# Sample-token input staging: a 128-partition load, its transposes, and the sum of squares behind its first RMS norm

A Trainium2 kernel in raw Bass, reviewed for correctness before it was run.

## The reference

~~~python
import jax, jax.numpy as jnp
from jax import lax
import numpy as np
D_MODEL = 1024
BATCH = 1
SEQ = 512
DEPTH = 1
DEC_BATCH = 1
DEC_SEQ = 32
PAST_LEN = 1024
CHUNK = 64
D_MIX = D_MODEL
D_MLSTM = D_MIX // 2
D_RET = D_MIX - D_MLSTM
H_M = 4
H_R = 4
DH_M = D_MLSTM // H_M
DH_R = D_RET // H_R
D_FF = ((8 * D_MODEL // 3 + 255) // 256) * 256
D_IN = 4 * D_MLSTM + 4 * D_RET + 2 * H_M
ROPE_BASE = 10000.0
EPS = 1e-6
GN_EPS = 1e-5
LOG_GAMMA = np.log(1.0 - 2.0 ** (-5.0 - np.arange(H_R))).astype(np.float32)
kernel_name = "hymba_mlstm_retention_macaron_stream_step"
def rms_norm(x, g):
    xf = x.astype(jnp.float32)
    y = xf * lax.rsqrt(jnp.mean(xf * xf, axis=-1, keepdims=True) + EPS)
    return (y * g.astype(jnp.float32)).astype(x.dtype)
def swiglu(x, wg, wu, wd):
    return (jax.nn.silu(x @ wg) * (x @ wu)) @ wd
def heads(a, n_heads):
    b, s, _ = a.shape
    return a.reshape(b, s, n_heads, -1).transpose(0, 2, 1, 3)
def head_group_norm(h, g):
    mu = jnp.mean(h, axis=-1, keepdims=True)
    var = jnp.mean(jnp.square(h - mu), axis=-1, keepdims=True)
    hn = (h - mu) * lax.rsqrt(var + GN_EPS)
    b, nh, s, d = h.shape
    return hn.transpose(0, 2, 1, 3).reshape(b, s, nh * d) * g.astype(jnp.float32)
def rope(x, pos):
    half = x.shape[-1] // 2
    inv = ROPE_BASE ** (-jnp.arange(half, dtype=jnp.float32) / half)
    ang = pos.astype(jnp.float32)[:, None] * inv[None, :]
    cos, sin = jnp.cos(ang), jnp.sin(ang)
    x1, x2 = x[..., :half], x[..., half:]
    return jnp.concatenate([x1 * cos - x2 * sin, x1 * sin + x2 * cos], axis=-1)
def mlstm_chunk(carry, inp):
    C, n, m = carry
    q, k, v, ig, lf = inp
    L = q.shape[2]
    b = jnp.cumsum(lf, axis=-1)
    causal = jnp.tril(jnp.ones((L, L), dtype=bool))
    logw = jnp.where(causal, b[..., :, None] - b[..., None, :] + ig[..., None, :], -jnp.inf)
    log_prev = b + m[..., None]
    m_t = jnp.maximum(log_prev, jnp.max(logw, axis=-1))
    w = jnp.exp(logw - m_t[..., None])
    a = jnp.exp(log_prev - m_t)
    s = jnp.einsum('bhtd,bhsd->bhts', q, k) * w
    num = a[..., None] * jnp.einsum('bhtd,bhde->bhte', q, C) + jnp.einsum('bhts,bhse->bhte', s, v)
    den = a * jnp.einsum('bhtd,bhd->bht', q, n) + jnp.sum(s, axis=-1)
    h = num / jnp.maximum(jnp.abs(den), jnp.exp(-m_t))[..., None]
    m_last = m_t[..., -1]
    w_last = jnp.exp(b[..., -1:] - b + ig - m_last[..., None])
    a_last = jnp.exp(b[..., -1] + m - m_last)
    C_new = a_last[..., None, None] * C + jnp.einsum('bhs,bhsd,bhse->bhde', w_last, k, v)
    n_new = a_last[..., None] * n + jnp.einsum('bhs,bhsd->bhd', w_last, k)
    return (C_new, n_new, m_last), h
def retention_chunk(R, inp):
    q, k, v = inp
    L = q.shape[2]
    lg = jnp.asarray(LOG_GAMMA)
    idx = jnp.arange(L, dtype=jnp.float32)
    diff = idx[:, None] - idx[None, :]
    decay = jnp.where(diff >= 0, jnp.exp(lg[:, None, None] * jnp.maximum(diff, 0.0)), 0.0)
    scores = jnp.einsum('bhtd,bhsd->bhts', q, k) * decay
    inner = jnp.einsum('bhts,bhse->bhte', scores, v)
    cross = jnp.exp(lg[:, None] * (idx + 1.0))
    out = inner + cross[:, :, None] * jnp.einsum('bhtd,bhde->bhte', q, R)
    tail = jnp.exp(lg[:, None] * (L - 1.0 - idx))
    R_new = jnp.exp(lg * L)[:, None, None] * R + jnp.einsum('hs,bhsd,bhse->bhde', tail, k, v)
    return R_new, out
def chunked_scan(step, state, seqs, L):
    def to_blocks(a):
        bsz, nh, s = a.shape[:3]
        return jnp.moveaxis(a.reshape(bsz, nh, s // L, L, *a.shape[3:]), 2, 0)
    state, out = lax.scan(step, state, tuple(to_blocks(a) for a in seqs))
    out = jnp.moveaxis(out, 0, 2)
    bsz, nh, nc, l, d = out.shape
    return state, out.reshape(bsz, nh, nc * l, d)
def hybrid_mixer(hn, pos, C, n, m, R, w_in, b_gates, g_gn_mlstm, g_gn_ret, w_out):
    f32 = jnp.float32
    S = hn.shape[1]
    L = min(CHUNK, S)
    proj = jnp.einsum('bsd,de->bse', hn, w_in).astype(f32)
    sizes = [D_MLSTM] * 4 + [D_RET] * 4 + [H_M, H_M]
    offs = np.cumsum(sizes)[:-1].tolist()
    mq, mk, mv, mo, rq, rk, rv, rg, i_pre, f_pre = jnp.split(proj, offs, axis=-1)
    bg = b_gates.astype(f32)
    q = heads(mq, H_M)
    k = heads(mk, H_M) * (DH_M ** -0.5)
    v = heads(mv, H_M)
    ig = jnp.transpose(i_pre + bg[:H_M], (0, 2, 1))
    lf = jnp.transpose(jax.nn.log_sigmoid(f_pre + bg[H_M:]), (0, 2, 1))
    (C_new, n_new, m_new), h_m = chunked_scan(mlstm_chunk, (C, n, m), (q, k, v, ig, lf), L)
    y_m = jax.nn.sigmoid(mo) * head_group_norm(h_m, g_gn_mlstm)
    qr = rope(heads(rq, H_R), pos)
    kr = rope(heads(rk, H_R), pos) * (DH_R ** -0.5)
    vr = heads(rv, H_R)
    R_new, h_r = chunked_scan(retention_chunk, R, (qr, kr, vr), L)
    y_r = jax.nn.silu(rg) * head_group_norm(h_r, g_gn_ret)
    y = jnp.concatenate([y_m, y_r], axis=-1).astype(hn.dtype) @ w_out
    return y, (C_new, n_new, m_new, R_new)
def trunk_layer(x, pos, C, n, m, R, g_ffn1, w_ffn1_gate, w_ffn1_up, w_ffn1_down, g_mix, w_in, b_gates,
                g_gn_mlstm, g_gn_ret, w_out, g_ffn2, w_ffn2_gate, w_ffn2_up, w_ffn2_down):
    x = x + 0.5 * swiglu(rms_norm(x, g_ffn1), w_ffn1_gate, w_ffn1_up, w_ffn1_down)
    y, st = hybrid_mixer(rms_norm(x, g_mix), pos, C, n, m, R, w_in, b_gates, g_gn_mlstm, g_gn_ret, w_out)
    x = x + y
    x = x + 0.5 * swiglu(rms_norm(x, g_ffn2), w_ffn2_gate, w_ffn2_up, w_ffn2_down)
    return x, st
def setup_inputs(seed: int = 0) -> dict:
    key = jax.random.key(seed)
    ks = jax.random.split(key, 24)
    nrm = jax.random.normal
    gain = lambda k, d: 1.0 + 0.02 * nrm(k, (DEPTH, d), jnp.float32)
    b_gates = jnp.concatenate([
        0.1 * nrm(ks[10], (DEPTH, H_M), jnp.float32),
        jnp.linspace(3.0, 6.0, H_M, dtype=jnp.float32)[None, :] + 0.1 * nrm(ks[11], (DEPTH, H_M), jnp.float32)], axis=-1)
    return {
        "x_prompt": nrm(ks[0], (BATCH, SEQ, D_MODEL), jnp.float32),
        "x_sample": nrm(ks[1], (DEC_BATCH, DEC_SEQ, D_MODEL), jnp.float32),
        "state_mlstm_C": 0.1 * nrm(ks[2], (DEPTH, DEC_BATCH, H_M, DH_M, DH_M), jnp.float32),
        "state_mlstm_n": 0.1 * nrm(ks[3], (DEPTH, DEC_BATCH, H_M, DH_M), jnp.float32),
        "state_mlstm_m": 0.5 * nrm(ks[4], (DEPTH, DEC_BATCH, H_M), jnp.float32),
        "state_ret_R": 0.1 * nrm(ks[5], (DEPTH, DEC_BATCH, H_R, DH_R, DH_R), jnp.float32),
        "g_ffn1": gain(ks[6], D_MODEL),
        "w_ffn1_gate": nrm(ks[7], (DEPTH, D_MODEL, D_FF), jnp.float32) * D_MODEL ** -0.5,
        "w_ffn1_up": nrm(ks[8], (DEPTH, D_MODEL, D_FF), jnp.float32) * D_MODEL ** -0.5,
        "w_ffn1_down": nrm(ks[9], (DEPTH, D_FF, D_MODEL), jnp.float32) * D_FF ** -0.5,
        "g_mix": gain(ks[12], D_MODEL),
        "w_in": nrm(ks[13], (DEPTH, D_MODEL, D_IN), jnp.float32) * D_MODEL ** -0.5,
        "b_gates": b_gates,
        "g_gn_mlstm": gain(ks[14], D_MLSTM),
        "g_gn_ret": gain(ks[15], D_RET),
        "w_out": nrm(ks[16], (DEPTH, D_MIX, D_MODEL), jnp.float32) * D_MIX ** -0.5,
        "g_ffn2": gain(ks[17], D_MODEL),
        "w_ffn2_gate": nrm(ks[18], (DEPTH, D_MODEL, D_FF), jnp.float32) * D_MODEL ** -0.5,
        "w_ffn2_up": nrm(ks[19], (DEPTH, D_MODEL, D_FF), jnp.float32) * D_MODEL ** -0.5,
        "w_ffn2_down": nrm(ks[20], (DEPTH, D_FF, D_MODEL), jnp.float32) * D_FF ** -0.5,
        "g_final": 1.0 + 0.02 * nrm(ks[21], (D_MODEL,), jnp.float32),
    }
def reference(x_prompt, x_sample, state_mlstm_C, state_mlstm_n, state_mlstm_m, state_ret_R,
              g_ffn1, w_ffn1_gate, w_ffn1_up, w_ffn1_down, g_mix, w_in, b_gates, g_gn_mlstm, g_gn_ret,
              w_out, g_ffn2, w_ffn2_gate, w_ffn2_up, w_ffn2_down, g_final):
    f32 = jnp.float32
    Bp, Sp = x_prompt.shape[0], x_prompt.shape[1]
    pos_p = jnp.arange(Sp)
    pos_s = PAST_LEN + jnp.arange(x_sample.shape[1])
    hp, hs = x_prompt, x_sample
    new_p, new_s = [], []
    for l in range(DEPTH):
        w = (g_ffn1[l], w_ffn1_gate[l], w_ffn1_up[l], w_ffn1_down[l], g_mix[l], w_in[l], b_gates[l],
             g_gn_mlstm[l], g_gn_ret[l], w_out[l], g_ffn2[l], w_ffn2_gate[l], w_ffn2_up[l], w_ffn2_down[l])
        hp, sp = trunk_layer(hp, pos_p,
                             jnp.zeros((Bp, H_M, DH_M, DH_M), f32), jnp.zeros((Bp, H_M, DH_M), f32),
                             jnp.zeros((Bp, H_M), f32), jnp.zeros((Bp, H_R, DH_R, DH_R), f32), *w)
        hs, ss = trunk_layer(hs, pos_s,
                             state_mlstm_C[l].astype(f32), state_mlstm_n[l].astype(f32),
                             state_mlstm_m[l].astype(f32), state_ret_R[l].astype(f32), *w)
        new_p.append(sp)
        new_s.append(ss)
    y_prompt = rms_norm(hp, g_final)
    y_sample = rms_norm(hs, g_final)
    C_p = jnp.stack([s[0] for s in new_p])
    n_p = jnp.stack([s[1] for s in new_p])
    m_p = jnp.stack([s[2] for s in new_p])
    R_p = jnp.stack([s[3] for s in new_p])
    C_s = jnp.stack([s[0] for s in new_s])
    n_s = jnp.stack([s[1] for s in new_s])
    m_s = jnp.stack([s[2] for s in new_s])
    R_s = jnp.stack([s[3] for s in new_s])
    return (y_prompt, y_sample, C_p, n_p, m_p, R_p, C_s, n_s, m_s, R_s)
_drawn_inputs = setup_inputs
def setup_inputs(seed=0):
    import zlib
    import numpy as np
    out = dict(_drawn_inputs(seed))
    spreads = {}
    factors = {'g_ffn1': 3.336, 'g_gn_mlstm': 8.0, 'g_gn_ret': 7.545, 'g_ffn2': 8.0, 'g_final': 2.743}
    for name, (base, spread) in spreads.items():
        noise = np.random.default_rng([zlib.crc32(name.encode()), seed]).standard_normal(out[name].shape)
        drawn = base * np.exp(spread * noise) if base else spread * noise
        out[name] = __import__('jax').numpy.asarray(drawn.astype(out[name].dtype))
    for name, factor in factors.items():
        out[name] = (out[name] * factor).astype(out[name].dtype)
    return out
~~~

## The kernel before

This version passed the check below.

Parts that the change does not touch are left out, as marked.

~~~python
from contextlib import ExitStack
import numpy as np
import concourse.bass as bass
from concourse import mybir
ALU = mybir.AluOpType
ACT = mybir.ActivationFunctionType
F32 = mybir.dt.float32
F32R = mybir.dt.float32r
P = 128
H = 4
EPS = 1e-6
GN_EPS = 1e-5
PAST_LEN = 1024
ROPE_BASE = 10000.0
LOG_GAMMA = np.log(1.0 - 2.0 ** (-5.0 - np.arange(H))).astype(np.float32)
def shape_tables(tp, ts):
    t = tp + ts
    half = P // 2
    inv = (np.float32(ROPE_BASE) ** (-np.arange(half, dtype=np.float32) / half)).astype(np.float32)
    pos = np.concatenate([np.arange(tp), PAST_LEN + np.arange(ts)]).astype(np.float32)
    ang = inv[:, None] * pos[None, :]
    cos = np.cos(ang).astype(np.float32)
# ... lines 23 to 34 left out
def hybrid_trunk_step(nc, x_prompt, x_sample, state_mlstm_C, state_mlstm_n, state_mlstm_m, state_ret_R,
# ... lines 36 to 39 left out
    TP, D = x_prompt.shape[1], x_prompt.shape[2]
    TS = x_sample.shape[1]
    T = TP + TS
    TH = T // 2
    DT = D // P
    F = w_ffn1_gate.shape[2]
    FT = F // P
    NC = TP // P
    CH = [slice(c * P, (c + 1) * P) for c in range(NC)] + [slice(TP, T)]
    V1 = P + 1
    assert D == 8 * P and T % 2 == 0 and TH <= 512 and TP == 512 and TS == 32
    STD = 4
    PAIRS = (range(0, 8), range(8, 18))
    FC, F0 = (12, FT - 12), (0, 12)
    DOWN_K = [[(0, 6), (6, 12)], [(0, 5), (5, FT - 12)]]
    UNITS_F, TILES_F = 2 * STD + 4 * DT, 2 * STD + 2 * DT
    U_F1 = 0
    U_GATE = U_F1 + UNITS_F
    U_IN = U_GATE + 1
    U_OUT = U_IN + 8 * H
    U_F2 = U_OUT + DT
    U_END = U_F2 + UNITS_F
    U_STD = (U_F1, U_F2)
    U_DOWN = [[u + 2 * STD + 2 * DT * c for c in range(2)] for u in U_STD]
    X_ORDER = (0, 1, NC, 2, 3)
    X_PIECES = [(c, half) for c in X_ORDER for half in ((0, 1) if c < NC else (0,))]
    X_BY_ACT = (2, 1)
    X_BY_DVE = [piece for piece in X_PIECES if piece != X_BY_ACT]
    LAST_CHUNKS = [(2, 3, NC), (0, 1)]
    LAST_COLS = [slice(2 * P, T), slice(0, 2 * P)]
    DVE_COLS, ACT_COLS = slice(0, 5 * P), slice(5 * P, D)
    RAW = 4
    T_F1 = 0
    T_GATE = T_F1 + TILES_F
    T_IN = T_GATE + 1
    T_OUT = T_IN + 8 * H
    T_F2 = T_OUT + DT
    T_STD = (T_F1, T_F2)
    T_DOWN = [[t + 2 * STD + DT * c for c in range(2)] for t in T_STD]
# ... lines 79 to 90 left out
    NP = 18
    KH = DT // 2
    BLOCKS = 7
    BANK = (0, 1, 0, 2, 0, 1, 0)
    OPENS = (0, 1, 3)
    NEGATED = (2, 6)
    KEPT = (0, 1, 2, 4)
# ... lines 98 to 103 left out
    with ExitStack() as ctx:
# ... lines 105 to 109 left out
        def sem(name):
            return ctx.enter_context(nc.semaphore(name))
# ... lines 112 to 131 left out
        y_tok = sb("y_tok", [P, NC + 1, D])
        x_gain = sb("x_gain", [P, 2, T])
        rms_tok = sb("rms_tok", [P, 2, NC + 1])
        rms_bias = sb("rms_bias", [P, NC + 1])
        assert at["next"] <= xg_end
        at["next"] = stage_region = xg_end
        x_tok = sb("x_tok", [P, NC + 1, D])
        gain_rows = sb("gain_rows", [5 * DT, P])
        x_squared = sb("x_squared", [P, D])
        x_sums = sb("x_sums", [P, NC + 1])
        x_rstd = sb("x_rstd", [P, NC + 1])
        minus_half = sb("minus_half", [P, NC + 1])
        at["next"] = stage_region
        h_region = at["next"]
        h_hi = sb("h_hi", [P, FC[0], T], F32R)
        h_lo = sb("h_lo", [P, FC[0], T], F32R)
        gate_n = sq
        h_f = sb("h_f", [P, T])
        x_op_hi = sb("x_op_hi", [P, 3, KH, TH], F32R)
        x_op_lo = sb("x_op_lo", [P, 3, KH, TH], F32R)
        w_src = sb("w_src", [P, BLOCKS - 1, KH, P])
        kept_region = at["next"]
        kept = sb("kept", [P, 2, 4, TH])
        pair_gate = sq, rstd
        pair_h = h_f, sq_sum
# ... lines 157 to 159 left out
        gate_r = sb("gate_r", [P, T])
        assert at["next"] <= ffn_end
        at["next"] = xg_region
        x_late_hi = sb("x_late_hi", [P, 4, KH, TH], F32R)
        x_late_lo = sb("x_late_lo", [P, 4, KH, TH], F32R)
        assert at["next"] <= xg_end
        at["next"] = h_region + STD * T * 4
        x_hat = sb("x_hat", [P, DT, T])
        assert at["next"] <= h_region + FC[0] * T * 4
        at["next"] = h_region + (FC[0] + STD) * T * 4
        x_sum = sb("x_sum", [P, 4, KH, TH])
# ... lines 171 to 222 left out
        I_ROW, F_ROW, E_ROW, LF_ROW, M_ROW = range(5)
        B_ROW, BM_ROW = F_ROW, E_ROW
        M_PREV, M_OUT = 4, 9
        ACT_CHUNKS = (NC - 1, NC)
        COS, SIN, DECAY, CROSS = 0, T, 2 * T, 2 * T + H * P
        TAIL, TAIL_S = CROSS + H * P, CROSS + H * P + H
        row_copy = nc.dram_tensor("row_copy", (H, T), F32, kind="Internal").ap()
        dense = [ctx.enter_context(nc.psum_tensor(f"dense{n}", [P, 2, 512], F32)) for n in range(2)]
        X = ctx.enter_context(nc.psum_tensor("core_banks", [P, 4, 512], F32))
# ... lines 232 to 243 left out
        SLOT = (3, 1, 2, 0)
# ... lines 245 to 268 left out
        X_NEEDS = (4, 9, 10, 8, 11, 12, 8)
# ... lines 270 to 273 left out
        def split_cols(ap):
            return ap.rearrange("p (a b) -> p a b", a=2)
        x_loaded = [sem(f"x_loaded{c}") for c in range(NC + 1)]
        x_end_loaded = sem("x_end_loaded")
        gains_loaded = sem("gains_loaded")
# ... lines 279 to 285 left out
        w_loaded = [sem(f"w_loaded{n}") for n in range(RAW)]
        gates_loaded = sem("gates_loaded")
        gate_slots_zeroed = sem("gate_slots_zeroed")
        w_hi_ready = sem("w_hi_ready")
        w_lo_ready = sem("w_lo_ready")
        unit_done = sem("unit_done")
        x_moved = sem("x_moved")
        x_taken = sem("x_taken")
        x_taken_act = sem("x_taken_act")
        x_summed = sem("x_summed")
        x_mean_ready = sem("x_mean_ready")
        x_rstd_ready = sem("x_rstd_ready")
        evicted = sem("evicted")
        sq_ready = sem("sq_ready")
        sq_added = sem("sq_added")
        xg_hi_ready = sem("xg_hi_ready")
        xg_lo_ready = sem("xg_lo_ready")
        norm_sums = sem("norm_sums")
        norm_root = sem("norm_root")
        rstd_ready = sem("rstd_ready")
        silu_ready = sem("silu_ready")
        silu_scaled = sem("silu_scaled")
        h_hi_ready = sem("h_hi_ready")
        h_lo_ready = sem("h_lo_ready")
        table_loaded = sem("table_loaded")
# ... lines 311 to 376 left out
        def chained(eng, s):
            count = [0]
            def link(ins):
                count[0] += 1
                ins.then_inc(s, 1)
                eng.wait_ge(s, count[0])
            return link
        def w_rows(w):
            return w[0].rearrange("(k p) n -> p k n", p=P)
        block = ctx.enter_context(nc.Block())
        @block.sync
        def _(sp):
            def load_x(c):
                if c == NC - 1:
                    sp.dma_start(x_tok[:, c, 0:D // 2], x_prompt[0, CH[c], 0:D // 2]).then_inc(x_loaded[c], 16)
                    sp.dma_start(x_tok[:, c, D // 2:D], x_prompt[0, CH[c], D // 2:D]).then_inc(x_end_loaded, 16)
                elif c < NC:
                    sp.dma_start(x_tok[:, c, :], x_prompt[0, CH[c], :]).then_inc(x_loaded[c], 16)
                else:
                    sp.dma_start(x_tok[0:TS, c, :], x_sample[0, :, :]).then_inc(x_loaded[c], 16)
            load_x(0)
            load_x(1)
            load_x(NC)
            load_x(2)
            def load_quarter(u, q):
                k = slice(q * DT // 4, (q + 1) * DT // 4)
                sp.dma_start(w_raw[:, u, k, :], w_rows((w_ffn1_gate, w_ffn1_up)[u])[:, k, 0:P]).then_inc(quarter_loaded[u][q], 16)
            load_quarter(0, 0)
            load_x(3)
            load_quarter(1, 0)
            load_quarter(0, 1)
            load_quarter(1, 1)
# ... lines 409 to 433 left out
            def load_down(n, c, u, w):
# ... lines 435 to 437 left out
                if u < RAW:
                    P_ = pair_index(n, PAIRS[c][-1])
# ... lines 440 to 484 left out
            for c in (2, 3, NC, 0, 1):
                sp.wait_ge(y_done[c], 1 if c >= 2 else 2)
                if c < NC:
                    sp.dma_start(y_prompt[0, CH[c], :], y_tok[:, c, :]).then_inc(stored, 16)
                else:
                    sp.dma_start(y_sample[0, :, :], y_tok[0:TS, c, :]).then_inc(stored, 16)
            sp.wait_ge(stored, 16 * (stores + NC + 1))
        @block.tensor
        def _(pe):
            KEEP_WARM = 8
            WARM_UP = 8
# ... lines 496 to 516 left out
            SUMS_K = (5, 5, 6)
            xg = (lambda kt: xg_hi[:, kt, :]), (lambda kt: xg_lo[:, kt, :])
            h_halves = (lambda kt: h_hi[:, kt, :]), (lambda kt: h_lo[:, kt, :])
            def tile_free(t, i=0, step=0):
                if t < 2:
                    pe.wait_ge(x_taken, len(X_BY_DVE) - 2 * (1 - t))
                    pe.wait_ge(x_taken_act, 1)
                    return
# ... lines 525 to 574 left out
            def plain(n, norm):
                for u in range(2 * STD):
# ... lines 577 to 596 left out
                    else:
                        product(s, bank_of(t), *xg, range(DT), True, True).then_inc(unit_done, 1)
            def pair(n, c, p):
                e, P_ = p % 2, pair_index(n, p)
                Q = P_ // 2
# ... lines 602 to 653 left out
            def turn_out(i, j):
# ... lines 655 to 658 left out
                for c in range(NC):
                    nc.tensor.transpose(X[:, b, CH[c]], x_gain[:, j % 2, CH[c]], ident[:, :])
                nc.tensor.transpose(X[0:TS, b + 1, 0:P], x_gain[:, j % 2, TP:T], ident[:, :]).then_inc(out_turned, 1)
            def last_tile(s, t):
                split = DOWN_K[1][1][0]
# ... lines 664 to 687 left out
            def turn_last(part):
# ... lines 689 to 691 left out
                for c in LAST_CHUNKS[part]:
                    out = X[:, 2, CH[c]] if c < NC else X[0:TS, 3, 0:P]
                    last = nc.tensor.transpose(out, x_gain[:, j % 2, CH[c]], ident[:, :])
                last.then_inc(out_turned, 1)
            def sum_last(part):
# ... lines 697 to 702 left out
            def turn_dummies(n):
                for _ in range(n):
                    nc.tensor.transpose(X[:, 1, 0:P], ident[:, :], ident[:, :])
            pe.wait_ge(ones_ready, 1)
            for _ in range(WARM_UP):
                nc.tensor.matmul(X[:, 1, 0:P], ones[:, :], ones[:, :], start=True, stop=True)
            pe.wait_ge(consts_ready, 2)
            for c, half in X_PIECES:
                if (c, half) == (2, 0):
                    pe.wait_ge(gains_loaded, 16 * 6)
                    nc.tensor.transpose(X[:, 3, 0:5 * DT], gain_rows[:, :], ident[0:5 * DT, 0:5 * DT]).then_inc(gains_moved, 1)
                pe.wait_ge(x_end_loaded if (c, half) == (NC - 1, 1) else x_loaded[c], 16)
                if c == NC:
                    for j in range(DT):
                        last = nc.tensor.transpose(X[:, 2, j * TS:(j + 1) * TS], x_tok[0:TS, c, j * P:(j + 1) * P],
                                                   ident[0:TS, 0:TS])
                else:
                    if c >= 2:
                        pe.wait_ge(x_taken, X_BY_DVE.index((c - 2, half)) + 1)
                    for k in range(DT // 2):
                        j = half * DT // 2 + k
                        last = nc.tensor.transpose(dense[c % 2][:, half, k * P:(k + 1) * P], x_tok[:, c, j * P:(j + 1) * P],
                                                   ident[:, :])
                last.then_inc(x_moved, 1)
            turn_dummies(KEEP_WARM)
            ffn(0, 0)
            def p(h, what, cols):
                return projected(h, what)[:, cols]
            def step_scores(h):
                if h >= H:
                    pe.wait_ge(rotated, 2 * (h - H) + 2)
                pe.wait_ge(evicted, T_IN + 4 * h + 3)
                if h:
                    pe.wait_ge(normed, h)
                    pe.wait_ge(normed_act, h)
                else:
                    pe.wait_ge(past_ready, 1)
                if h:
                    pe.wait_ge(y_ready, h)
                for c in range(NC):
                    nc.tensor.transpose(X[:, 0, CH[c]], p(h, 1, CH[c]), ident[:, :])
                for c in range(NC):
                    nc.tensor.transpose(X[:, 1, CH[c]], p(h, 2, CH[c]), ident[:, :])
                nc.tensor.transpose(X[:, 2, 0:P], sample_block(h, 1), ident[:, :])
                nc.tensor.transpose(X[:, 2, P:2 * P], sample_block(h, 2), ident[:, :])
                for c in range(NC):
                    nc.tensor.matmul(X[:, 3, CH[c]], p(h, 1, CH[c]), p(h, 0, CH[c]), start=True, stop=True)
                nc.tensor.matmul(X[:, 2, 2 * P:2 * P + TS], sample_block(h, 1), p(h, 0, CH[NC]),
                                 start=True, stop=True).then_inc(scores_done, 1)
            def step_updates(h):
                pe.wait_ge(scores_weighted, h + 1)
# ... lines 754 to 773 left out
            def step_turn(h):
# ... lines 775 to 777 left out
                for c in range(NC):
                    nc.tensor.transpose(flat[:, CH[c]], o_tok[:, c, :], ident[:, :])
                nc.tensor.transpose(flat[:, TP:TP + P], o_tok[:, NC, :], ident[:, :]).then_inc(turned, 1)
            def first_rows():
                pe.wait_ge(gate_cols_ready, 1)
# ... lines 783 to 799 left out
            norm_sums_of(1)
            gates_product(range(SUMS_K[1], DT), False, True).then_inc(unit_done, 1)
            for h in range(2 * H):
                for u in range(4):
# ... lines 804 to 806 left out
                    if h == 0 and u == 2:
                        product(s, bank_of(t), *xg, range(6), True, False)
                        gate_columns()
                        product(s, bank_of(t), *xg, range(6, DT), False, True).then_inc(unit_done, 1)
                    elif u == 3:
                        early = 1 if h else 3
# ... lines 813 to 815 left out
                        else:
                            first_rows()
                        product(s, bank_of(t), *xg, range(early, DT), False, True).then_inc(unit_done, 1)
                    else:
                        product(s, bank_of(t), *xg, range(DT), True, True).then_inc(unit_done, 1)
                    if u == 3:
                        step_scores(h)
# ... lines 823 to 839 left out
            for j in range(3):
                product(U_OUT + j, out_tile(j), y_hi, y_lo, [DT - 1], False, True).then_inc(unit_done, 1)
            for j in range(3, DT):
                pe.wait_ge(w_lo_ready, U_OUT + j + 1)
                if j < 5:
                    pe.wait_ge(evicted, T_OUT + j - 2)
                else:
                    tile_free(T_OUT + j)
                product(U_OUT + j, out_tile(j), y_hi, y_lo, range(DT), True, True).then_inc(unit_done, 1)
            ffn(1, 2)
        @block.scalar
        def _(act):
# ... lines 852 to 871 left out
            def square(j, norm):
                act.wait_ge(sq_added, DT * (norm - 1) + j)
                nc.scalar.activation(sq[:, :], xT[:, j, :], ACT.Square).then_inc(sq_ready, 1)
            def normed_hi(i, j, t, g, step):
                if t is not None:
# ... lines 877 to 887 left out
            def ffn(n, norm):
                plain(n, norm)
                for c in range(2):
# ... lines 891 to 896 left out
                    Q = pair_index(n, PAIRS[c][-1]) // 2
# ... lines 898 to 925 left out
            def copy_product(n, p, o):
                e, P_ = p % 2, pair_index(n, p)
                act.wait_ge(product_done, BLOCKS * P_ + o + 1)
                nc.scalar.activation(kept[:, e, KEPT.index(o), :], pair_banks(e)[BANK[o]], ACT.Copy).then_inc(product_copied, 1)
            def pair_h_to_hi(c, p, Q, m):
                act.wait_ge(pair_h_made, 2 * Q + 2 - m)
# ... lines 932 to 941 left out
            def first_pair(n):
                Q = pair_index(n, 0) // 2
# ... lines 944 to 1052 left out
                nc.scalar.dma_start(gain_rows[n * DT:(n + 1) * DT, :], g[0].rearrange("(k p) -> k p", p=P)).then_inc(gains_loaded, 16)
            nc.scalar.dma_start(gain_rows[G_FINAL:G_FINAL + DT, :], g_final.rearrange("(k p) -> k p", p=P)).then_inc(gains_loaded, 16)
            nc.scalar.dma_start(gain_rows[G_GN:G_GN + H, :], g_gn_mlstm[0].rearrange("(k p) -> k p", p=P)).then_inc(gains_loaded, 16)
            nc.scalar.dma_start(gain_rows[G_GN + H:G_GN + 2 * H, :], g_gn_ret[0].rearrange("(k p) -> k p", p=P)).then_inc(gains_loaded, 16)
            act.wait_ge(consts_ready, 2)
            link(nc.scalar.activation(unused[:, :], eps[:, :], ACT.Square))
            def square_x(n, c):
                act.wait_ge(x_loaded[c], 16)
                if c == NC - 1:
                    act.wait_ge(x_end_loaded, 16)
                if n:
                    act.wait_ge(x_summed, n)
                r = P if c < NC else TS
                nc.scalar.activation(x_squared[0:r, :], x_tok[0:r, c, :], ACT.Square, accum_out=x_sums[0:r, c:c + 1])\
                    .then_inc(x_summed, 1)
            for n, c in enumerate(X_ORDER[:-2]):
                square_x(n, c)
            act.wait_ge(gains_moved, 1)
            nc.scalar.activation(gains[:, :], X[:, 3, 0:5 * DT], ACT.Copy).then_inc(gains_ready, 1)
            act.wait_ge(x_moved, X_PIECES.index(X_BY_ACT) + 1)
            c, half = X_BY_ACT
            a = half * DT // 2
            nc.scalar.activation(xT[:, a:a + DT // 2, CH[c]], dense[c % 2][:, half, :].rearrange("p (k d) -> p k d", d=P), ACT.Copy)\
                .then_inc(x_taken_act, 1)
            def quarter_to_hi(u, q):
                k = slice(q * DT // 4, (q + 1) * DT // 4)
# ... lines 1079 to 1081 left out
            for j in range(DT):
                act.wait_ge(x_taken, len(X_BY_DVE) - (j < DT // 2))
                if j == DT // 2:
                    act.wait_ge(x_taken_act, 1)
# ... lines 1086 to 1199 left out
        def _(dve):
# ... lines 1201 to 1230 left out
            def ffn(n, norm):
                plain(n, norm)
                for c in range(2):
# ... lines 1234 to 1240 left out
                    Q = pair_index(n, last) // 2
# ... lines 1242 to 1245 left out
            def sum_t2(n, p):
# ... lines 1247 to 1249 left out
                if P_ > 1:
                    dve.wait_ge(block_lo, BLOCKS * (P_ - 1))
                nc.vector.tensor_tensor(source(e, 2), source(e, 1), source(e, 5), ALU.add).then_inc(pair_summed, 1)
            def sum_t4(n, p):
                e, P_ = p % 2, pair_index(n, p)
                dve.wait_ge(block_lo, BLOCKS * P_ + 3)
                dve.wait_ge(block_loaded[e][3], 16 * (P_ // 2 + 1))
                nc.vector.tensor_tensor(source(e, 6), source(e, 2), source(e, 3), ALU.add).then_inc(pair_summed, 1)
            def block_to_lo(n, p, o):
                dve.wait_ge(block_hi, BLOCKS * pair_index(n, p) + o + 1)
# ... lines 1260 to 1287 left out
            def gate_first(n, p, Q):
                P_ = pair_index(n, p)
# ... lines 1290 to 1292 left out
                dve.wait_ge(product_copied, 4 * P_ + 1)
                nc.vector.tensor_tensor(pair_gate[0][:, 0:TH], pair_banks(0)[2], kept[:, 0, 0, :], ALU.add).then_inc(pair_gate_made, 1)
            def gate_second(n, p):
                dve.wait_ge(product_copied, 4 * pair_index(n, p) + 4)
                nc.vector.tensor_tensor(pair_gate[1][:, TH:T], kept[:, 0, 3, :], kept[:, 0, 1, :], ALU.add).then_inc(pair_gate_made, 1)
            def gate_third(n, p):
                dve.wait_ge(product_done, BLOCKS * pair_index(n, p) + 6)
                nc.vector.scalar_tensor_tensor(pair_gate[1][:, 0:TH], pair_banks(0)[1], -1.0, kept[:, 0, 2, :], ALU.mult, ALU.subtract)\
                    .then_inc(pair_gate_made, 1)
            def up_first(n, p):
                P_ = pair_index(n, p)
# ... lines 1304 to 1308 left out
                dve.wait_ge(product_copied, 4 * P_ + 1)
                nc.vector.tensor_tensor(pair_h[0][:, 0:TH], pair_banks(1)[2], kept[:, 1, 0, :], ALU.add).then_inc(pair_up_taken, 1)
            def up_first_gated(Q):
                dve.wait_ge(pair_up_taken, 2 * Q + 1)
# ... lines 1313 to 1335 left out
            def first_pair(n):
                Q = pair_index(n, 0) // 2
# ... lines 1338 to 1440 left out
            def down(n, c, norm):
                for j in range(DT):
# ... lines 1443 to 1470 left out
                    if norm or j:
                        dve.wait_ge(sq_added, DT * norm + j)
                    nc.vector.tensor_tensor(sq[:, :], xT[:, j, :], xT[:, j, :], ALU.mult).then_inc(sq_ready, 1)
                    if n == 0 and j == DT - 1:
                        dve.wait_ge(sq_ready, DT)
                        nc.vector.tensor_tensor(sq_sum[:, :], sq_sum[:, :], sq[:, :], ALU.add).then_inc(sq_added, 1)
                    if n == 0:
                        normed_lo(0, j, 1, G_MIX, 0)
                    elif j:
                        take_out(0, j - 1)
            def add_residual(s, unit_step, i, j, tile, factor, step):
                dve.wait_ge(unit_done, s + 1 + unit_step * i)
                x = split_cols(xT[:, j + step * i, :])
                nc.vector.scalar_tensor_tensor(x, halves(tile), factor, x, ALU.mult, ALU.add).then_inc(evicted, 1)
            def last_residual(part, tile):
                cols, j = LAST_COLS[part], DT - 1
                dve.wait_ge(last_part_done, part + 1)
                nc.vector.scalar_tensor_tensor(xT[:, j, cols], tile[:, part, 0:cols.stop - cols.start], 0.5, xT[:, j, cols],
                                               ALU.mult, ALU.add).then_inc(last_part_taken, 1)
                dve.wait_ge(last_part_taken, part + 1)
                dve.wait_ge(sq_added, DT * 3 - 1)
                nc.vector.tensor_tensor(sq[:, cols], xT[:, j, cols], xT[:, j, cols], ALU.mult).then_inc(sq_ready, 1)
                if part == 0:
                    dve.wait_ge(sq_ready, DT * 3)
                    nc.vector.tensor_tensor(sq[:, cols], sq[:, cols], sq_sum[:, cols], ALU.add).then_inc(last_summed, 1)
            def take_last(part):
                chunks, j = LAST_CHUNKS[part], DT - 1
# ... lines 1498 to 1511 left out
                n = P if c < NC else TS
                dve.wait_ge(final_rstd, part + 1)
                dve.wait_ge(out_taken, DT + part)
                nc.vector.tensor_scalar(y_tok[0:n, c, cols], y_tok[0:n, c, cols], rms_tok[0:n, 1, c:c + 1], None, ALU.mult)\
                    .then_inc(y_done[c], 1)
            for c, half in X_BY_DVE:
                dve.wait_ge(x_moved, X_PIECES.index((c, half)) + 1)
                if c < NC:
                    tiles = dense[c % 2][:, half, :].rearrange("p (k d) -> p k d", d=P)
                    a = half * DT // 2
                    nc.vector.tensor_copy(xT[:, a:a + DT // 2, CH[c]], tiles).then_inc(x_taken, 1)
                else:
                    tiles = X[:, 2, 0:DT * TS].rearrange("p (k d) -> p k d", d=TS)
                    nc.vector.tensor_copy(xT[:, :, CH[c]], tiles).then_inc(x_taken, 1)
            def quarter_to_lo(u, q):
                k = slice(q * DT // 4, (q + 1) * DT // 4)
                dve.wait_ge(quarter_hi[u], q + 1)
                nc.vector.tensor_tensor(w_lo[:, u, k, :], w_raw[:, u, k, :], w_hi[:, u, k, :].bitcast(F32), ALU.subtract)\
                    .then_inc(quarter_lo[u], 1)
            quarter_to_lo(0, 0)
            for j in range(DT):
                normed_lo(0, j, 0, G_FFN1, 0)
                if j == 0:
                    quarter_to_lo(1, 0)
                if j == 1:
                    quarter_to_lo(0, 1)
                    quarter_to_lo(1, 1)
                if j == 3:
                    for u in range(2):
                        dve.wait_ge(w_hi_ready, u + 1)
                        nc.vector.tensor_tensor(w_lo[:, u, DT // 2:DT, :], w_raw[:, u, DT // 2:DT, :],
                                                w_hi[:, u, DT // 2:DT, :].bitcast(F32), ALU.subtract).then_inc(w_lo_ready, 1)
            dve.wait_ge(x_summed, NC + 1)
            nc.vector.tensor_scalar(x_rstd[:, :], x_sums[:, :], 1.0 / D, EPS, ALU.mult, ALU.add).then_inc(x_mean_ready, 1)
            ffn(0, 0)
            def take(t, out, scale=None):
                if scale is None:
                    return nc.vector.tensor_tensor(split_cols(out), halves(bank_of(t)), split_cols(rstd[:, :]), ALU.mult)
                return nc.vector.scalar_tensor_tensor(split_cols(out), halves(bank_of(t)), scale, split_cols(rstd[:, :]),
                                                      ALU.mult, ALU.mult)
            def take_rotated(t, n):
                if n:
                    dve.wait_ge(rotated, n)
                else:
                    dve.wait_ge(tables_scaled, 1)
                tile = halves(bank_of(t))
# ... lines 1558 to 1562 left out
            def gate_rows_start():
# ... lines 1564 to 1574 left out
                nc.vector.scalar_tensor_tensor(rows[:, F_ROW, :], rows[:, F_ROW, :], row_small[:, 1:2], rows[:, LF_ROW, :],
                                               ALU.add, ALU.add).then_inc(gates_biased, 1)
                nc.vector.tensor_scalar(row_small[:, M_PREV:M_PREV + 1], row_small[:, 2:3], 0.0, None, ALU.mult)
                nc.vector.tensor_copy(row_small[:, M_PREV + NC:M_PREV + NC + 1], row_small[:, 2:3])
# ... lines 1579 to 1636 left out
            def step_norm(h):
# ... lines 1638 to 1656 left out
                if h < H:
                    link(nc.vector.reciprocal(inv, den))
                    link(nc.vector.tensor_tensor(var, mean_var[:, :, 1], inv, ALU.mult))
                    link(nc.vector.tensor_tensor(var, var, inv, ALU.mult))
                    nc.vector.tensor_scalar(var, var, GN_EPS, None, ALU.add).then_inc(var_ready, 1)
                    dve.wait_ge(root_ready, h + 1)
                    link(nc.vector.tensor_tensor(scale, root, inv, ALU.mult))
                else:
                    nc.vector.tensor_scalar(var, mean_var[:, :, 1], GN_EPS, None, ALU.add).then_inc(var_ready, 1)
                    dve.wait_ge(root_ready, h + 1)
                    link(nc.vector.tensor_copy(scale, root))
# ... lines 1668 to 1681 left out
            def step_arg(h):
# ... lines 1683 to 1690 left out
                nc.vector.tensor_tensor(grid(weights_arg[:, 0:TP]), grid(row), m, ALU.add)
                nc.vector.tensor_tensor(weights_arg[0:TS, TP:T], row_end, mask[0:TS, 0:TS], ALU.add).then_inc(arg_ready, 1)
            split_lo(0, U_IN + 1, 0)
            invert_root(1)
# ... lines 1695 to 1737 left out
                if j > 2:
                    add_residual(U_OUT + j, 0, 0, j, out_tile(j), 1.0, 0)
                normed_lo(0, j, 2, G_FFN2, 0)
            ffn(1, 2)
        @block.gpsimd
        def _(pool):
            link = chained(pool, pool_step)
            def triangle(ap, pattern, op, fill, base=0, mult=1):
                return nc.gpsimd.affine_select(out=ap, in_=ap, compare_op=op, fill=fill, base=base, pattern=pattern,
                                               channel_multiplier=mult)
            nc.gpsimd.memset(ones[:, :], 1.0).then_inc(ones_ready, 1)
            link(nc.gpsimd.memset(ident[:, :], 0.0))
            link(nc.gpsimd.memset(x_sums[:, :], 0.0))
            triangle(ident[:, :], [[-1, P]], ALU.not_equal, 1.0).then_inc(consts_ready, 1)
            nc.gpsimd.memset(eps[:, :], EPS).then_inc(consts_ready, 1)
            def add_square(i, j, norm, step, reset=False):
                if reset:
                    pool.wait_ge(norm_sums, norm)
                    link(nc.gpsimd.memset(sq_sum[:, :], 0.0))
                pool.wait_ge(sq_ready, DT * (norm - 1) + j + 1 + step * i)
                if not reset:
                    pool.wait_ge(sq_added, DT * (norm - 1) + j + step * i)
                nc.gpsimd.tensor_tensor(sq_sum[:, :], sq_sum[:, :], sq[:, :], ALU.add).then_inc(sq_added, 1)
            def add_blocks(n, p, w):
                e, P_ = p % 2, pair_index(n, p)
                a = pair_tile(p) * P
                quarter = lambda k, m: w_rows(w)[:, KH * k:KH * (k + 1), a + m * P:a + (m + 1) * P]
                pool.wait_ge(block_loaded[e][1], 16 * (P_ // 2 + 1))
                nc.gpsimd.dma_start(source(e, 1), quarter(0, 0), accum_op=ALU.add).then_inc(block_summed[e][1], 16)
                pool.wait_ge(block_loaded[e][4], 16 * (P_ // 2 + 1))
                nc.gpsimd.dma_start(source(e, 4), quarter(1, 1), accum_op=ALU.add).then_inc(block_summed[e][4], 16)
            def ffn(n, norm, w_gate, w_up):
                for p in range(NP):
                    add_blocks(n, p, (w_gate, w_up)[p % 2])
                pool.wait_ge(pair_h_lo, NP * (n + 1))
                for j in range(DT - 1):
                    add_square(0, j, norm + 1, 0, reset=j == 0)
                    if n == 0 and j == DT - 2:
                        pool.wait_ge(unit_done, U_GATE - 3)
                        nc.gpsimd.memset(w_hi[:, U_GATE % 4, :, :].bitcast(F32), 0.0).then_inc(gate_slots_zeroed, 1)
            link(nc.gpsimd.memset(sq_sum[:, :], 0.0))
            link(nc.gpsimd.memset(minus_half[:, :], -0.5))
            pool.wait_ge(x_mean_ready, 1)
            nc.gpsimd.tensor_tensor(x_rstd[:, :], x_rstd[:, :], minus_half[:, :], ALU.pow).then_inc(x_rstd_ready, 1)
            ffn(0, 0, w_ffn1_gate, w_ffn1_up)
            pool.wait_ge(unit_done, U_GATE)
            link(nc.gpsimd.memset(mask[:, :], 0.0))
            link(triangle(mask[:, :], [[1, P]], ALU.is_ge, -1e30, mult=-1))
            link(nc.gpsimd.memset(sel[:, :, :], 1.0))
            link(triangle(sel[:, :, :], [[-1, H], [0, P]], ALU.is_equal, 0.0))
            nc.gpsimd.memset(row_cols[:, :], 0.0)
            nc.gpsimd.memset(scores[:, TP:T], 0.0)
            nc.gpsimd.memset(k_tail[:, NC, :], 0.0)
            nc.gpsimd.memset(v_tok[:, NC, 0:P], 0.0)
            nc.gpsimd.memset(o_tok[:, NC, :], 0.0)
# ... lines 1793 to 1798 left out
            def step_q_past(h):
                if h < H:
                    pool.wait_ge(past_ready, h + 1)
                    pool.wait_ge(evicted, T_IN + 4 * h + 1)
                else:
                    pool.wait_ge(rotated, 2 * (h - H) + 1)
                if h:
                    pool.wait_ge(mixed_done, h)
                if h < H:
                    nc.gpsimd.tensor_tensor(q_past[:, :], projected(h, 0), past[:, :], ALU.mult).then_inc(q_past_ready, 1)
# ... lines 1809 to 1815 left out
            def step_root(h):
                pool.wait_ge(var_ready, h + 1)
                nc.gpsimd.tensor_tensor(small[:, 3, :], small[:, 2, :], small[:, 6, :], ALU.pow).then_inc(root_ready, 1)
            def step_y_lo(h):
                pool.wait_ge(y_hi_ready, h + 1)
                nc.gpsimd.tensor_tensor(y_lo(h), y_f[:, :], y_hi(h).bitcast(F32), ALU.subtract).then_inc(y_lo_ready, 1)
            def spread_row(h):
                if h > 2:
                    pool.wait_ge(arg_ready, h - 1)
                    pool.wait_ge(past_ready, h - 1)
                nc.gpsimd.dma_start(row_all[:, h % 2, :], row_copy[h:h + 1, :].broadcast_to([P, T])).then_inc(row_landed[h % 2], 16)
            pool.wait_ge(gate_rows_ready, 1)
            nc.gpsimd.dma_start(row_copy[:, :], rows[:, BM_ROW, :]).then_inc(rows_copied, 16)
            pool.wait_ge(rows_copied, 16)
            spread_row(1)
            spread_row(2)
            for h in range(2 * H):
                for u in range(4):
                    if h == 1 and u == 3:
                        spread_row(3)
                    if h >= H and u < 2:
                        pool.wait_ge(evicted, T_IN + 4 * h + u + 1)
                        nc.gpsimd.tensor_tensor(projected(h, u), rot[:, 0, :], rot[:, 1, :], ALU.add).then_inc(rotated, 1)
                    if h == 1 and u == 3:
                        pool.wait_ge(table_loaded, 16)
                        pool.wait_ge(rstd_ready, 2)
                        nc.gpsimd.tensor_tensor(table[:, COS:COS + T], table[:, COS:COS + T], rstd[:, :], ALU.mult)
                        nc.gpsimd.tensor_tensor(table[:, SIN:SIN + T], table[:, SIN:SIN + T], rstd[:, :], ALU.mult)\
# ... lines 1844 to 1854 left out
_INS = ['x_prompt', 'x_sample', 'state_mlstm_C', 'state_mlstm_n', 'state_mlstm_m', 'state_ret_R', 'g_ffn1',
        'w_ffn1_gate', 'w_ffn1_up', 'w_ffn1_down', 'g_mix', 'w_in', 'b_gates', 'g_gn_mlstm', 'g_gn_ret', 'w_out',
        'g_ffn2', 'w_ffn2_gate', 'w_ffn2_up', 'w_ffn2_down', 'g_final']
def kernel(**inputs):
# ... lines 1859 to 1870 left out
    for name, a in arrays.items():
        args.append(nc.dram_tensor(name, a.shape, _mybir.dt.from_np(a.dtype), kind="ExternalInput").ap())
    for i, shape in enumerate(outs):
        args.append(nc.dram_tensor(f"out_{i}", shape, _mybir.dt.float32, kind="ExternalOutput").ap())
# ... lines 1875 to 1878 left out
~~~

## The change

The 32 sample tokens used to be loaded as 32 rows of 1024. They now fill all 128 partitions, four quarter-rows of 256 columns per token, so that the DMA, the squaring pass and the transposes cover a full tile and only two transposes are needed instead of eight. A 0/1 selection matrix on TensorE adds the four partial sums of squares of each token, and VectorE turns that result into the sample column of `x_rstd`. The other four columns are computed as before, and GpSimd takes the power once both parts are in.

~~~diff
--- before.py
+++ after.py
@@ -61,8 +61,12 @@
     U_END = U_F2 + UNITS_F
     U_STD = (U_F1, U_F2)
     U_DOWN = [[u + 2 * STD + 2 * DT * c for c in range(2)] for u in U_STD]
     X_ORDER = (0, 1, NC, 2, 3)
+    SAMPLE_PARTS = P // TS
+    SAMPLE_COLS = D // SAMPLE_PARTS
+    SAMPLE_TURNS = SAMPLE_COLS // P
+    assert TS * SAMPLE_PARTS == P and SAMPLE_TURNS * P * SAMPLE_PARTS == D
     X_PIECES = [(c, half) for c in X_ORDER for half in ((0, 1) if c < NC else (0,))]
     X_BY_ACT = (2, 1)
     X_BY_DVE = [piece for piece in X_PIECES if piece != X_BY_ACT]
     LAST_CHUNKS = [(2, 3, NC), (0, 1)]
@@ -140,8 +144,9 @@
         x_squared = sb("x_squared", [P, D])
         x_sums = sb("x_sums", [P, NC + 1])
         x_rstd = sb("x_rstd", [P, NC + 1])
         minus_half = sb("minus_half", [P, NC + 1])
+        sample_pick = sb("sample_pick", [P, TS])
         at["next"] = stage_region
         h_region = at["next"]
         h_hi = sb("h_hi", [P, FC[0], T], F32R)
         h_lo = sb("h_lo", [P, FC[0], T], F32R)
@@ -294,8 +299,10 @@
         x_taken_act = sem("x_taken_act")
         x_summed = sem("x_summed")
         x_mean_ready = sem("x_mean_ready")
         x_rstd_ready = sem("x_rstd_ready")
+        sample_summed = sem("sample_summed")
+        picks_ready = sem("picks_ready")
         evicted = sem("evicted")
         sq_ready = sem("sq_ready")
         sq_added = sem("sq_added")
         xg_hi_ready = sem("xg_hi_ready")
@@ -392,9 +399,10 @@
                     sp.dma_start(x_tok[:, c, D // 2:D], x_prompt[0, CH[c], D // 2:D]).then_inc(x_end_loaded, 16)
                 elif c < NC:
                     sp.dma_start(x_tok[:, c, :], x_prompt[0, CH[c], :]).then_inc(x_loaded[c], 16)
                 else:
-                    sp.dma_start(x_tok[0:TS, c, :], x_sample[0, :, :]).then_inc(x_loaded[c], 16)
+                    sp.dma_start(x_tok[:, c, 0:SAMPLE_COLS], x_sample[0].rearrange("t (q d) -> (t q) d", q=SAMPLE_PARTS))\
+                        .then_inc(x_loaded[c], 16)
             load_x(0)
             load_x(1)
             load_x(NC)
             load_x(2)
@@ -712,19 +720,22 @@
                     pe.wait_ge(gains_loaded, 16 * 6)
                     nc.tensor.transpose(X[:, 3, 0:5 * DT], gain_rows[:, :], ident[0:5 * DT, 0:5 * DT]).then_inc(gains_moved, 1)
                 pe.wait_ge(x_end_loaded if (c, half) == (NC - 1, 1) else x_loaded[c], 16)
                 if c == NC:
-                    for j in range(DT):
-                        last = nc.tensor.transpose(X[:, 2, j * TS:(j + 1) * TS], x_tok[0:TS, c, j * P:(j + 1) * P],
-                                                   ident[0:TS, 0:TS])
+                    for j in range(SAMPLE_TURNS):
+                        last = nc.tensor.transpose(X[:, 2, j * P:(j + 1) * P], x_tok[:, c, j * P:(j + 1) * P], ident[:, :])
                 else:
                     if c >= 2:
                         pe.wait_ge(x_taken, X_BY_DVE.index((c - 2, half)) + 1)
                     for k in range(DT // 2):
                         j = half * DT // 2 + k
                         last = nc.tensor.transpose(dense[c % 2][:, half, k * P:(k + 1) * P], x_tok[:, c, j * P:(j + 1) * P],
                                                    ident[:, :])
                 last.then_inc(x_moved, 1)
+            pe.wait_ge(picks_ready, 1)
+            pe.wait_ge(x_summed, X_ORDER.index(NC) + 1)
+            nc.tensor.matmul(X[0:TS, 3, 5 * DT:5 * DT + 1], sample_pick[:, :], x_sums[:, NC:NC + 1], start=True, stop=True)\
+                .then_inc(sample_summed, 1)
             turn_dummies(KEEP_WARM)
             ffn(0, 0)
             def p(h, what, cols):
                 return projected(h, what)[:, cols]
@@ -1061,10 +1072,10 @@
                 if c == NC - 1:
                     act.wait_ge(x_end_loaded, 16)
                 if n:
                     act.wait_ge(x_summed, n)
-                r = P if c < NC else TS
-                nc.scalar.activation(x_squared[0:r, :], x_tok[0:r, c, :], ACT.Square, accum_out=x_sums[0:r, c:c + 1])\
+                n_cols = D if c < NC else SAMPLE_COLS
+                nc.scalar.activation(x_squared[:, 0:n_cols], x_tok[:, c, 0:n_cols], ACT.Square, accum_out=x_sums[:, c:c + 1])\
                     .then_inc(x_summed, 1)
             for n, c in enumerate(X_ORDER[:-2]):
                 square_x(n, c)
             act.wait_ge(gains_moved, 1)
@@ -1520,10 +1531,11 @@
                     tiles = dense[c % 2][:, half, :].rearrange("p (k d) -> p k d", d=P)
                     a = half * DT // 2
                     nc.vector.tensor_copy(xT[:, a:a + DT // 2, CH[c]], tiles).then_inc(x_taken, 1)
                 else:
-                    tiles = X[:, 2, 0:DT * TS].rearrange("p (k d) -> p k d", d=TS)
-                    nc.vector.tensor_copy(xT[:, :, CH[c]], tiles).then_inc(x_taken, 1)
+                    tiles = X[:, 2, 0:SAMPLE_COLS].rearrange("p (j t q) -> p j q t", t=TS, q=SAMPLE_PARTS)
+                    nc.vector.tensor_copy(xT[:, :, CH[c]].rearrange("p (q j) t -> p j q t", j=SAMPLE_TURNS), tiles)\
+                        .then_inc(x_taken, 1)
             def quarter_to_lo(u, q):
                 k = slice(q * DT // 4, (q + 1) * DT // 4)
                 dve.wait_ge(quarter_hi[u], q + 1)
                 nc.vector.tensor_tensor(w_lo[:, u, k, :], w_raw[:, u, k, :], w_hi[:, u, k, :].bitcast(F32), ALU.subtract)\
@@ -1540,10 +1552,13 @@
                     for u in range(2):
                         dve.wait_ge(w_hi_ready, u + 1)
                         nc.vector.tensor_tensor(w_lo[:, u, DT // 2:DT, :], w_raw[:, u, DT // 2:DT, :],
                                                 w_hi[:, u, DT // 2:DT, :].bitcast(F32), ALU.subtract).then_inc(w_lo_ready, 1)
+            dve.wait_ge(sample_summed, 1)
+            nc.vector.tensor_scalar(x_rstd[0:TS, NC:NC + 1], X[0:TS, 3, 5 * DT:5 * DT + 1], 1.0 / D, EPS, ALU.mult, ALU.add)\
+                .then_inc(x_mean_ready, 1)
             dve.wait_ge(x_summed, NC + 1)
-            nc.vector.tensor_scalar(x_rstd[:, :], x_sums[:, :], 1.0 / D, EPS, ALU.mult, ALU.add).then_inc(x_mean_ready, 1)
+            nc.vector.tensor_scalar(x_rstd[:, 0:NC], x_sums[:, 0:NC], 1.0 / D, EPS, ALU.mult, ALU.add).then_inc(x_mean_ready, 1)
             ffn(0, 0)
             def take(t, out, scale=None):
                 if scale is None:
                     return nc.vector.tensor_tensor(split_cols(out), halves(bank_of(t)), split_cols(rstd[:, :]), ALU.mult)
@@ -1746,11 +1761,14 @@
                 return nc.gpsimd.affine_select(out=ap, in_=ap, compare_op=op, fill=fill, base=base, pattern=pattern,
                                                channel_multiplier=mult)
             nc.gpsimd.memset(ones[:, :], 1.0).then_inc(ones_ready, 1)
             link(nc.gpsimd.memset(ident[:, :], 0.0))
-            link(nc.gpsimd.memset(x_sums[:, :], 0.0))
+            link(nc.gpsimd.memset(x_rstd[:, :], 1.0))
             triangle(ident[:, :], [[-1, P]], ALU.not_equal, 1.0).then_inc(consts_ready, 1)
             nc.gpsimd.memset(eps[:, :], EPS).then_inc(consts_ready, 1)
+            link(nc.gpsimd.memset(sample_pick[:, :], 1.0))
+            link(triangle(sample_pick[:, :], [[-SAMPLE_PARTS, TS]], ALU.is_ge, 0.0))
+            triangle(sample_pick[:, :], [[SAMPLE_PARTS, TS]], ALU.is_ge, 0.0, base=SAMPLE_PARTS - 1, mult=-1).then_inc(picks_ready, 1)
             def add_square(i, j, norm, step, reset=False):
                 if reset:
                     pool.wait_ge(norm_sums, norm)
                     link(nc.gpsimd.memset(sq_sum[:, :], 0.0))
@@ -1776,9 +1794,9 @@
                         pool.wait_ge(unit_done, U_GATE - 3)
                         nc.gpsimd.memset(w_hi[:, U_GATE % 4, :, :].bitcast(F32), 0.0).then_inc(gate_slots_zeroed, 1)
             link(nc.gpsimd.memset(sq_sum[:, :], 0.0))
             link(nc.gpsimd.memset(minus_half[:, :], -0.5))
-            pool.wait_ge(x_mean_ready, 1)
+            pool.wait_ge(x_mean_ready, 2)
             nc.gpsimd.tensor_tensor(x_rstd[:, :], x_rstd[:, :], minus_half[:, :], ALU.pow).then_inc(x_rstd_ready, 1)
             ffn(0, 0, w_ffn1_gate, w_ffn1_up)
             pool.wait_ge(unit_done, U_GATE)
             link(nc.gpsimd.memset(mask[:, :], 0.0))
~~~

## The check

The check is the build for the chip, then a run in the instruction-level simulator with its race detector on. The run must end, and the outputs must be finite and agree with the reference within bounds. The ways it can end:

A. it passes
B. a data race: two accesses to the same memory (SBUF, PSUM or DRAM) that nothing orders, a PSUM bank conflict among them
C. a semaphore race: a wait that different increments can meet, or an increment or clear that is not ordered with a wait and can change what the wait sees
D. deadlock or hang: instructions wait on each other for ever, whether the build finds the cycle, the simulator stops, or the run times out
E. NaN or inf turns up in an output or on the way
F. wrong values: finite, but they differ from the reference by more than the check allows
G. a read of memory that was never written or still holds another tile's data, or an access out of bounds
H. the build refuses the kernel: no space, an operand or instruction that the hardware rules do not allow, or a check of the builder such as low-precision accumulation
I. the chip stops the program with an error

## The review, before the run

**Layout.** `SAMPLE_PARTS` = 4, `SAMPLE_COLS` = 256, `SAMPLE_TURNS` = 2. The load puts `x_sample[t, 256q+d]` at partition `4t+q`. The merged `(t q)` dim has one stride of 256, so the rearrange is legal. Transpose j leaves feature `256q+128j+p` of token t in column `128j+4t+q` of X bank 2. The copy reads `(j t q)` and writes feature tile `2q+j` through `"p (q j) t -> p j q t"`. Both sides are [128, 2, 4, 32] and agree.

**Selection matrix.** The first select keeps `p-4t >= 0`, the second `3-p+4t >= 0`, so exactly p = 4t..4t+3 stay 1. The matmul gives [32, 1], the right sums in fp32.

**Uninitialised reads.** Dropping the `x_sums` memset is safe if `accum_out` overwrites, because every column now gets all 128 rows. `x_tok[:, NC, 256:]` is never read in the code shown. Rows 32..127 of `x_rstd[:, NC]` hold 1.0 from the new memset, so the whole-tile `pow` is finite.

**Order on `x_rstd`.** The Pool memset is linked before `picks_ready`. PE waits for that, and DVE waits for `sample_summed`. The two DVE writes are disjoint and each raises `x_mean_ready`; Pool waits for 2.

**Counts.** ACT squares chunks 0, 1, NC first, each waiting for its predecessor. `x_summed >= 3` therefore means column NC is written. Later ACT writes go to columns 2 and 3, disjoint from PE's read.

**Space.** Staging is about 25.3 KB, inside the 26112 bytes of `h_hi`. `sample_pick` lands under the last `x_hat` tile, as `x_rstd` already did. Its reader finishes before the rstd chain that `x_hat` should depend on.

**Deadlock.** `picks_ready` and the third square depend on nothing that PE does after the matmul. No cycle found.

**PSUM bank 3 of X: least trust.** The accesses are:
- PE transposes the gains into `X[:, 3, 0:5 * DT]` and raises `gains_moved`.
- ACT runs `square_x` for chunks 0, 1 and NC, waits for `gains_moved`, then reads `X[:, 3, 0:5 * DT]` and raises `gains_ready`.
- PE's new matmul writes `X[0:TS, 3, 5 * DT:5 * DT + 1]`: same bank, quadrant 0, column 40.

Columns 0..39 and column 40 share no bytes, but they share bank × quadrant. The Trainium skill's PSUM page says that two engines on one bank and quadrant collide even at disjoint columns, and that guarding must go by bank.

PE's waits before the matmul are `ones_ready`, `consts_ready`, `gains_loaded`, the x loads, `x_taken` (at most 4 here), `picks_ready` and `x_summed >= 3`. The third `x_summed` increment comes from the square *before* ACT's gains copy in program order. `x_taken` comes from DVE, whose copies wait only on `x_moved` in the code shown. PE does not wait for `x_taken_act` until `tile_free`, after the matmul. Nothing shown makes PE wait for `gains_ready`, so the ACT read and PE write are unordered.

In time, the copy probably ends well before chunk 3 has arrived and been transposed. A detector that needs actual overlap, or compares only bytes, would stay silent. One that follows semaphore order at bank grain would report it. `pe.wait_ge(gains_ready, 1)` before the matmul would close the gap.

**The rest of that bank.** DVE reads column 40 after `normed_lo`, which should depend on ACT work after the gains copy. PE's later writes to that bank should come after its wait on `x_rstd_ready`, which follows that read. Both look ordered.

Chances: A 34, B 54, C 2, D 2, E 1, F 2, G 2, H 2, I 1.

Forecast: B

## The result

The version failed with a data race.

~~~text
PsumBankConflict: PSUM bank conflict (core 0): PE WRITE(core_banks) and the earlier Activation READ(core_banks) both use PSUM bank 7, partitions 0-31, and nothing orders them: the earlier instruction is Activation instruction #11 and engine PE is only synchronized with Activation instructions through #10. Two engines may not access one 2048-byte PSUM bank within the same 32-partition quadrant at the same time, reads included and whether or not their bytes overlap (here partitions 0-127 on Activation and 0-31 on PE): the bank is one single-ported RAM per partition and the hardware does not arbitrate. On trn2 the NEFF runs to completion and NRT reports TRAINIUM_NC_ERROR_TYPE_PSUM_COLLISION (NRT_EXEC_COMPLETED_WITH_ERR, code 1004), a colliding read can return corrupted data and a colliding Activation or DVE write is mostly dropped; measured for every pairing of a PE write, an Activation read or write and a DVE read or write in one block, clean across quadrants and across banks. Order the two with a semaphore wait, or put them on different banks. (neuron-cc's scheduler fences such pairs, in a pass concourse does not run; Tile serializes the accesses to each PSUM bank.)
Prior Instruction I-9920 : ACT Activation wait:S[gains_moved]>=1 out=[dt.float32@gains_57_set:[[40, 128], [1, 40]]] in=[dt.float32@core_banks_set+1536:[[2048, 128], [1, 40]], 0, 1, 0] func=ActivationFunctionType.Copy  update:S[gains_ready]++1
Current Instruction I-847 :  PE Matmult wait:S[x_summed]>=3 out=[dt.float32@core_banks_set+1576:[[2048, 32], [1, 1]]] in=[dt.float32@x_sums_71_set+4:[[5, 128], [1, 1]], dt.float32@sample_pick_74_set:[[32, 128], [1, 32]]] start_tensor_calc=True stop_tensor_calc=True tile_size=(128, 32) tile_position=(0, 0)  update:S[sample_summed]++1
~~~

## The repair

A later version passed the same check. Against the failing version:

~~~diff
--- before.py
+++ after.py
@@ -727,19 +727,19 @@
                     if c >= 2:
                         pe.wait_ge(x_taken, X_BY_DVE.index((c - 2, half)) + 1)
                     for k in range(DT // 2):
                         j = half * DT // 2 + k
                         last = nc.tensor.transpose(dense[c % 2][:, half, k * P:(k + 1) * P], x_tok[:, c, j * P:(j + 1) * P],
                                                    ident[:, :])
                 last.then_inc(x_moved, 1)
             pe.wait_ge(picks_ready, 1)
             pe.wait_ge(x_summed, X_ORDER.index(NC) + 1)
-            nc.tensor.matmul(X[0:TS, 3, 5 * DT:5 * DT + 1], sample_pick[:, :], x_sums[:, NC:NC + 1], start=True, stop=True)\
+            nc.tensor.matmul(X[0:TS, 0, 0:1], sample_pick[:, :], x_sums[:, NC:NC + 1], start=True, stop=True)\
                 .then_inc(sample_summed, 1)
             turn_dummies(KEEP_WARM)
             ffn(0, 0)
             def p(h, what, cols):
                 return projected(h, what)[:, cols]
             def step_scores(h):
                 if h >= H:
                     pe.wait_ge(rotated, 2 * (h - H) + 2)
                 pe.wait_ge(evicted, T_IN + 4 * h + 3)
@@ -1548,19 +1548,19 @@
                 if j == 1:
                     quarter_to_lo(0, 1)
                     quarter_to_lo(1, 1)
                 if j == 3:
                     for u in range(2):
                         dve.wait_ge(w_hi_ready, u + 1)
                         nc.vector.tensor_tensor(w_lo[:, u, DT // 2:DT, :], w_raw[:, u, DT // 2:DT, :],
                                                 w_hi[:, u, DT // 2:DT, :].bitcast(F32), ALU.subtract).then_inc(w_lo_ready, 1)
             dve.wait_ge(sample_summed, 1)
-            nc.vector.tensor_scalar(x_rstd[0:TS, NC:NC + 1], X[0:TS, 3, 5 * DT:5 * DT + 1], 1.0 / D, EPS, ALU.mult, ALU.add)\
+            nc.vector.tensor_scalar(x_rstd[0:TS, NC:NC + 1], X[0:TS, 0, 0:1], 1.0 / D, EPS, ALU.mult, ALU.add)\
                 .then_inc(x_mean_ready, 1)
             dve.wait_ge(x_summed, NC + 1)
             nc.vector.tensor_scalar(x_rstd[:, 0:NC], x_sums[:, 0:NC], 1.0 / D, EPS, ALU.mult, ALU.add).then_inc(x_mean_ready, 1)
             ffn(0, 0)
             def take(t, out, scale=None):
                 if scale is None:
                     return nc.vector.tensor_tensor(split_cols(out), halves(bank_of(t)), split_cols(rstd[:, :]), ALU.mult)
                 return nc.vector.scalar_tensor_tensor(split_cols(out), halves(bank_of(t)), scale, split_cols(rstd[:, :]),
                                                       ALU.mult, ALU.mult)
~~~

## Which parts matter

Each of these was run through the same check:

- only the part of the repair at lines 736 to 736 (from `nc.tensor.matmul(X[0:TS, 3, 5 * DT:5 * DT + 1], sample_pick[:, :], x_s`) of the failing version: read memory that it had not written, or went out of bounds ("RuntimeError: Attempt to read data for psum tensor core_banks (id: 3) accessed memory that's uninitialized")
- only the part of the repair at lines 1557 to 1557 (from `nc.vector.tensor_scalar(x_rstd[0:TS, NC:NC + 1], X[0:TS, 3, 5 * DT:5 *`) of the failing version: failed with a data race, as before

## Why

**The fault.** The new matmul shares a PSUM bank and quadrant with an earlier ScalarE read, and no semaphore orders PE after that read. Two pairs of lines cause it:

- ScalarE: `act.wait_ge(gains_moved, 1)`, then `nc.scalar.activation(gains[:, :], X[:, 3, 0:5 * DT], ACT.Copy).then_inc(gains_ready, 1)`. It reads columns 0 to 39 of bank 3 of `core_banks`, on all 128 partitions.
- PE: `pe.wait_ge(x_summed, X_ORDER.index(NC) + 1)`, then the matmul into `X[0:TS, 3, 5 * DT:5 * DT + 1]`. It writes column 40 of the same bank, on partitions 0 to 31.

The tool names the bank as PSUM bank 7. The offsets in the message agree: the copy starts at `core_banks_set+1536`, which is three banks of 512 fp32 columns. The matmul starts at 1576, which is 40 columns further on.

**How the message arises.** `X_ORDER.index(NC) + 1` is 3, and the message shows the PE wait as `S[x_summed]>=3`. ScalarE runs `square_x` for chunks 0, 1 and NC, and the last of these raises `x_summed` to 3. The gains copy follows in program order and raises `gains_ready`, not `x_summed`. The message puts the copy at Activation #11 and PE's knowledge at #10. The printed order makes #10 the square of chunk NC, though the tool does not print that instruction.

`gains_moved` orders PE's transpose before the copy. It does not order the copy before PE's next write to the bank. That would take a wait on `gains_ready`, or on something later on ScalarE, and PE has none before the matmul. The bytes are disjoint, but the message states that this does not matter.

**The repair.** It has two lines. The matmul now writes `X[0:TS, 0, 0:1]`, and the VectorE `tensor_scalar` reads the same place. The first line removes the conflict, because ScalarE's copy stays in bank 3 while the matmul goes to bank 0. The second keeps the reader with its writer.

The runs of parts show that both are needed:

- The matmul line alone leaves VectorE reading column 40 of bank 3, which this matmul no longer writes. That run stopped with an uninitialised read of `core_banks`.
- The VectorE line alone leaves the matmul in bank 3, and the same race was reported.

This is a cure, not a silenced check: the two accesses are now in different banks, so no order between them is needed. The `SAMPLE_*` constants, the load, the transposes, the strided copy, the selection matrix and the `x_mean_ready` counts were not touched by the repair and have nothing to do with the fault.

**Not settled.** `pe.wait_ge(gains_ready, 1)` before the original matmul should also order the pair, and without a deadlock, since the copy depends only on earlier ScalarE work and a transpose PE has already issued; not run. Some users of bank 0 of `core_banks` lie in lines left out, so only the passing run shows that they are ordered against the new write and read.

## On a chip

It can do harm: the Trainium skill's page "PSUM — Partial Sum Buffer" reports that a TensorE write beside a ScalarE read in one bank and quadrant raises `PSUM_COLLISION` and can corrupt the read, even with disjoint columns, which here could spoil `gains`. It needs overlap in time: if ScalarE runs late, its third square releases PE just as the gains copy becomes next in line, but if `x` chunk 3 arrives last, the copy has probably finished. No chip run is shown, so how often the two would meet is not known.

## The review in hindsight

The forecast was right, and the place it trusted least was the faulty one. The deciding step was to list the accesses to bank 3 of `X` around the matmul and then the PE waits ahead of it. That showed that the third `x_summed` increment "comes from the square *before* ACT's gains copy in program order", which is the #10 against #11 of the tool message. It also judged by bank and quadrant, so the disjoint columns did not mislead it.

One step was weaker. The remark that "the copy probably ends well before chunk 3 has arrived and been transposed" considers only the case where the `x` load is late. When ScalarE is late, the wait on `x_summed` releases PE right before the copy, so the semaphore itself can bring the two accesses together. Part of the 34 for a pass presumably rested on a detector that needs overlap or compares bytes. The message shows one that follows semaphore order by bank and quadrant.

The wait on `gains_ready` that the review proposed is a different repair from the one that passed; not run.

## What to carry to other kernels

When a new result is placed in unused columns of a PSUM bank, list every engine that touches that bank and quadrant, and find the wait that orders each pair; disjoint columns do not separate them. A wait on another engine's semaphore covers that engine at most up to the instruction that raised it to the awaited value, so check whether the access in question comes before or after that increment in program order. If a result moves to another bank, move its writer and its reader together: here either line alone still failed.
